# A change to a kernel

A Trainium2 kernel in raw Bass. Each change is traced through the code before it is run; then its result is given, and at the end why.

## The inputs

From the reference program:

~~~python
D_MODEL = 1024
BATCH = 1
SEQ = 512
DEPTH = 1
SSD_EXPAND = 2
D_INNER = SSD_EXPAND * D_MODEL
SSD_HEAD_DIM = 64
SSD_HEADS = D_INNER // SSD_HEAD_DIM
SSD_GROUPS = 4
SSD_HEADS_PER_GROUP = SSD_HEADS // SSD_GROUPS
D_STATE = 128
CONV_WIDTH = 4
CHUNK = 128
D_CONV = D_INNER + 2 * SSD_GROUPS * D_STATE
POOL_WIDTH = D_MODEL
POOL_WINDOWS = (2, 4, 8, 16)
POOL_GROUPS = len(POOL_WINDOWS)
POOL_GROUP_DIM = POOL_WIDTH // POOL_GROUPS
N_BRANCHES = 2
D_IN_PROJ = D_INNER + D_CONV + SSD_HEADS + POOL_WIDTH + N_BRANCHES * D_MODEL
N_EXPERTS = 32
TOP_K = 4
D_EXPERT = D_MODEL
SWIGLU_LIMIT = 7.0
SWIGLU_ALPHA = 1.702
MOE_BLOCK = 128
D_PLE = 256
EPS = 1e-6
kernel_name = "hybrid_ssd_pool_moe_block"
_drawn_inputs = setup_inputs
def setup_inputs(seed: int = 0) -> dict:
    key = jax.random.key(seed)
    ks = jax.random.split(key, 32)
    f32 = jnp.float32
    nrm = lambda k, shape, s: jax.random.normal(k, shape, f32) * s
    gain = lambda k, shape: 1.0 + 0.02 * jax.random.normal(k, shape, f32)
    dt_init = jnp.exp(jax.random.uniform(ks[7], (DEPTH, SSD_HEADS), f32, np.log(1e-3), np.log(1e-1)))
    return {
        "x": nrm(ks[0], (BATCH, SEQ, D_MODEL), 1.0),
        "p": nrm(ks[1], (DEPTH, BATCH, SEQ, D_PLE), 1.0),
        "mix_norm_g": gain(ks[2], (DEPTH, D_MODEL)),
        "w_in": nrm(ks[3], (DEPTH, D_MODEL, D_IN_PROJ), D_MODEL ** -0.5),
        "conv_w": nrm(ks[4], (DEPTH, CONV_WIDTH, D_CONV), CONV_WIDTH ** -0.5),
        "conv_b": nrm(ks[5], (DEPTH, D_CONV), 0.02),
        "dt_bias": dt_init + jnp.log(-jnp.expm1(-dt_init)),
        "a_log": jnp.log(jax.random.uniform(ks[8], (DEPTH, SSD_HEADS), f32, 1.0, 16.0)),
        "d_skip": gain(ks[9], (DEPTH, SSD_HEADS)),
        "ssd_norm_g": gain(ks[10], (DEPTH, D_INNER)),
        "w_ssd_out": nrm(ks[11], (DEPTH, D_INNER, D_MODEL), D_INNER ** -0.5),
        "pool_w": nrm(ks[12], (DEPTH, POOL_GROUPS, POOL_GROUP_DIM, POOL_GROUP_DIM), POOL_GROUP_DIM ** -0.5),
        "pool_scale": gain(ks[13], (DEPTH, POOL_WIDTH)),
        "w_mix_out": nrm(ks[14], (DEPTH, D_MODEL, D_MODEL), D_MODEL ** -0.5),
        "ffn_norm_g": gain(ks[15], (DEPTH, D_MODEL)),
        "w_router": nrm(ks[16], (DEPTH, D_MODEL, N_EXPERTS), D_MODEL ** -0.5),
        "b_router": nrm(ks[17], (DEPTH, N_EXPERTS), 0.01),
        "w_gate_up": nrm(ks[18], (DEPTH, N_EXPERTS, D_MODEL, 2 * D_EXPERT), D_MODEL ** -0.5),
        "b_gate_up": nrm(ks[19], (DEPTH, N_EXPERTS, 2 * D_EXPERT), 0.02),
        "w_down": nrm(ks[20], (DEPTH, N_EXPERTS, D_EXPERT, D_MODEL), D_EXPERT ** -0.5),
        "b_down": nrm(ks[21], (DEPTH, N_EXPERTS, D_MODEL), 0.02),
        "ple_norm_g": gain(ks[22], (DEPTH, D_MODEL)),
        "w_ple_gate": nrm(ks[23], (DEPTH, D_MODEL, D_MODEL), D_MODEL ** -0.5),
        "w_ple_proj": nrm(ks[24], (DEPTH, D_PLE, D_MODEL), D_PLE ** -0.5),
        "final_norm_g": gain(ks[25], (D_MODEL,)),
    }
def setup_inputs(seed=0):
    import zlib
    import numpy as np
    out = dict(_drawn_inputs(seed))
    spreads = {}
    factors = {'d_skip': 3.636,
     'b_router': 3.105,
     'b_gate_up': 6.429,
     'b_down': 7.399,
     'ple_norm_g': 46.752,
     'final_norm_g': 7.863}
    for name, (base, spread) in spreads.items():
        noise = np.random.default_rng([zlib.crc32(name.encode()), seed]).standard_normal(out[name].shape)
        drawn = base * np.exp(spread * noise) if base else spread * noise
        out[name] = __import__('jax').numpy.asarray(drawn.astype(out[name].dtype))
    for name, factor in factors.items():
        out[name] = (out[name] * factor).astype(out[name].dtype)
    return out
~~~

## The kernel

This version passes the check below. Parts that the changes do not touch are left out, as marked.

~~~python
import math
import numpy as np
from contextlib import ExitStack
import concourse.bass as bass
from concourse import mybir
F32 = mybir.dt.float32
BF16 = mybir.dt.bfloat16
I32 = mybir.dt.int32
U32 = mybir.dt.uint32
F32R = mybir.dt.float32r
ACT = mybir.ActivationFunctionType
ALU = mybir.AluOpType
AX = mybir.AxisListType
P = 128
SEQ = 512
CH = SEQ // P
DM = 1024
KD = DM // P
# ... lines 19 to 25 left out
CT = 24
EPS = 1e-6
NE = 32
TOPK = 4
PASSES = SEQ // P
# ... lines 31 to 39 stand in the diff
Z0, X0 = 0, DI
B0 = X0 + DI
# ... lines 42 to 44 left out
GS0 = U0 + DM
GP0 = GS0 + DM
# ... lines 47 to 51 left out
        self.eng, self.sem, self.n, self.base = eng, sem, 0, 0
# ... lines 53 to 99 left out
LAST_TILE |= {"M0": ("MO", 3, 1), "M1": ("MO", 3, 1), "PJ": ("PP", 3, 1)}
LOADS = weight_order()
# ... lines 102 to 108 stand in the diff
            final_norm_g, out):
    ctx = ExitStack()
    with ctx:
        top = [-(-nc.sbuf_base // 64) * 64]
        def here(name, shape, dt):
            off = top[0]
            top[0] = -(-(off + int(np.prod(shape[1:])) * mybir.dt.size(dt)) // 64) * 64
            assert top[0] <= nc.sbuf_usable_end, name
            return nc.alloc_sbuf_tensor_at(name, shape, dt, offset=off)
        def sem(name):
            return ctx.enter_context(nc.semaphore(name))
        ident = here("ident", [P, P], F32)
# ... lines 121 to 129 left out
        sel = here("sel", [3 * NE, NE], BF16)
        bparts = here("bparts", [3 * NE, 3 * DM], BF16)
# ... lines 132 to 134 left out
        tok_idx = here("tok_idx", [P, NE + 1], I32)
        dst_idx = here("dst_idx", [P, NE], I32)
# ... lines 137 to 165 left out
        X = here("X", [P, CH, DM], F32)
# ... lines 167 to 209 left out
        ring = [here(f"ring{i}", [P, 2 * DM], F32) for i in range(RING)]
        split_h = [here(f"split_h{i}", [P, 2 * DM], F32R) for i in range(SPLIT)]
        split_l = [here(f"split_l{i}", [P, 2 * DM], F32R) for i in range(SPLIT)]
# ... lines 213 to 221 stand in the diff
        experts_end = top[0]
        onehot = [here(f"onehot{i}", [P, CH, P], BF16) for i in range(2)]
        icur = here("icur", [P, 1], I32)
        dcur = here("dcur", [P, 1], I32)
        wpg = [here(f"wpg{i}", [P, KD, 512], F32) for i in range(2)]
# ... lines 227 to 236 left out
        x2 = [here(f"x2_{i}", [P, DM], F32) for i in range(CH)]
        h3 = [here(f"h3_{i}", [P, DM], F32) for i in range(2)]
        h3T = [here(f"h3T{i}", [P, KD, P], F32) for i in range(2)]
        ogain = here("ogain", [P, DM], F32)
        gt = [here(f"gt{i}", [P, DM], F32) for i in range(2)]
        junk3 = here("junk3", [P, DM], F32)
# ... lines 243 to 253 stand in the diff
        y_rows = nc.dram_tensor("y_rows", [ROWS, DM], F32, kind="Internal").ap()
        x_v = x[0].rearrange("(c p) d -> p c d", p=P)
        out_v = out[0].rearrange("(c p) d -> p c d", p=P)
        win_v = w_in[0].rearrange("(k p) f -> p k f", p=P)
        gates_v = win_v[:, :, GS0:GS0 + 2 * DM].rearrange("p k (s f) -> p k s f", s=2)
# ... lines 259 to 286 left out
        logits_mm, chosen_done, rank_mm = sem("logits_mm"), sem("chosen_done"), sem("rank_mm")
# ... lines 288 to 299 stand in the diff
                                                             (nc.sync, "sp"))}
# ... lines 301 to 305 left out
        ft_done, ft_free, pg_done, pg_read, o_done = sem("ft_done"), sem("ft_free"), sem("pg_done"), sem("pg_read"), sem("o_done")
# ... lines 307 to 325 left out
        def alone(eng):
            eng.sem_inc(passed[eng.engine], 1)
# ... lines 328 to 330 left out
                    "C": lambda: cT[g % 2][:, :]}[key[0]]()
# ... lines 332 to 339 stand in the diff
                with eng.If(rows > j * P):
# ... lines 341 to 343 left out
        def _(sp):
            for c in range(CH):
                sp.dma_start(X[:, c, :], x_v[:, c, :]).then_inc(x_loaded[c], 16)
            for dst, src in ((praw1[0:8, :], mix_norm_g[0]), (praw1[8:104, :], conv_w[0].rearrange("t f -> (t f)")),
                             (praw1[104:128, :], conv_b[0]), (praw2[0:8, :], pool_scale[0]),
                             (praw2[8:24, :], ssd_norm_g[0]), (praw2[24:32, :], ple_norm_g[0])):
                sp.dma_start(dst, src.rearrange("(r q) -> r q", q=P)).then_inc(par_loaded, 16)
            for dst, src in ((dtb, dt_bias), (aexp, a_log), (dsk, d_skip), (brt, b_router)):
                sp.dma_start(dst[:, :], src[0].partition_broadcast(P)).then_inc(par_loaded, 16)
            sp.dma_start(wr[:, :, :], w_router[0].rearrange("(k p) e -> p k e", p=P)).then_inc(par_loaded, 16)
            sp.dma_start(wdt[:, :, :], win_v[:, :, DT0:DT0 + HEADS]).then_inc(dtw_loaded, 16)
            for m in range(3):
                rows = slice(m * NE, m * NE + NE)
                sp.dma_start(braw[rows, 0:2 * DM], b_gate_up[0]).then_inc(bias_loaded, 16)
                sp.dma_start(braw[rows, 2 * DM:], b_down[0]).then_inc(bias_loaded, 16)
            def load(k, s):
# ... lines 360 to 362 left out
                if k[:2] == "BC":
                    v = full.rearrange("p (k s f) -> p s k f", k=KD, s=2)
                    for i, col in enumerate((B0, C0)):
                        sp.dma_start(v[:, i], win_v[:, :, col + n * P:col + n * P + P]).then_inc(w_loaded[s], 16)
                elif k == "PW":
                    v = full.rearrange("p (g i o) -> p g i o", g=4, i=2)
                    for g in range(4):
                        sp.dma_start(v[:, g], pool_w[0, g].rearrange("(i p) o -> p i o", p=P)).then_inc(w_loaded[s], 16)
# ... lines 371 to 376 left out
                elif k[0] == "G":
                    v = full.rearrange("p (k s f) -> p s k f", k=KD, s=2)
                    for i in range(2):
                        sp.dma_start(v[:, i], gates_v[:, :, i, n * 256:n * 256 + 256]).then_inc(w_loaded[s], 16)
                elif k[0] == "M":
                    sp.dma_start(half, wmo_v[:, :, n * 512:n * 512 + 512]).then_inc(w_loaded[s], 16)
                else:
                    col = {"X": X0, "Z": Z0, "U": U0}[k[0]] + n * 512
                    sp.dma_start(half, win_v[:, :, col:col + 512]).then_inc(w_loaded[s], 16)
            last = {}
            for k, s in LOADS:
                if s in last:
                    wait_proj(sp, LAST_TILE[last[s]])
                load(k, s)
                last[s] = k
            for c in range(CH):
                sp.wait_ge(h2_done, c + 1)
                sp.dma_start(h_rows[c * P:c * P + P, :], h2[:, c, :]).then_inc(rows_stored, 16)
                sp.dma_start(x1_rows[c * P:c * P + P, :], X[:, c, :]).then_inc(rows_stored, 16)
# ... lines 396 to 422 stand in the diff
            sp.wait_ge(route_done, 1)
            for j in passes(sp):
                weights(j)
            for c in range(CH):
                sp.dma_start(x2[c][:, :], x1_rows[c * P:c * P + P, :]).then_inc(x2_loaded[c], 16)
            sp.dma_start(ogain[:, :], final_norm_g.partition_broadcast(P)).then_inc(ogain_loaded, 16)
            sp.wait_ge(moe_end, 1)
            for c in range(CH):
                rows = y_rows[c * ROWS // CH:(c + 1) * ROWS // CH, :].rearrange("(p k) d -> p k d", k=TOPK)
                for k in range(TOPK):
                    sp.dma_start(yr[c][:, k, :], rows[:, k, :]).then_inc(yr_loaded[c][k], 16)
            for c in range(CH):
                sp.wait_ge(o_done, c + 1)
                sp.dma_start(out_v[:, c, :], o_sb[c % 2][:, :]).then_inc(out_stored[c % 2], 16)
            for i in range(2):
                sp.wait_ge(out_stored[i], 16 * CH // 2)
        @block.gpsimd
        def _(pool):
# ... lines 441 to 462 left out
            pool.sem_inc(consts_done, 1)
# ... lines 464 to 480 left out
            for s in range(GR * CH):
# ... lines 482 to 496 left out
                g.tensor_tensor(heads(xdd[:, :]), heads(xdt[:, :]), spread(dstate[:, c, hs]),
                                ALU.mult).then_inc(xd_done, 1)
                if s + 2 < GR * CH:
                    row_load(s + 2)
                if gg == GR - 1:
                    for i in range(2):
                        t = 2 * c + i
                        wait_proj_read(pool, ("U", c, i))
                        src, k = 0, 1
                        for n in range(c + 1):
                            dst = 1 + n % 2
# ... lines 508 to 511 left out
                            src, k = dst, 2 * k
# ... lines 513 to 518 left out
            def gather(m, col, steps):
                if not (isinstance(m, int) and m == 0):
                    pool.wait_ge(xg_loaded, 16 * m)
                    alone(pool)
                g.tensor_copy(icur[:, :], col).then_inc(idx_done, 1)
                pool.wait_ge(idx_done, steps)
                alone(pool)
                g.indirect_dma_start(out=xg[:, :], out_offset=None, in_=h_rows,
                                     in_offset=bass.IndirectOffsetOnAxis(ap=icur[:, 0:1], axis=0),
                                     bounds_check=SEQ - 1, oob_is_err=False
                                     ).then_inc(xg_loaded, 16)
            def scatter(n, col, steps):
                pool.wait_ge(y_evac, n + 2)
                alone(pool)
                g.tensor_copy(dcur[:, :], col).then_inc(idx_done, 1)
                pool.wait_ge(idx_done, steps)
                alone(pool)
                g.indirect_dma_start(out=y_rows, out_offset=bass.IndirectOffsetOnAxis(ap=dcur[:, 0:1], axis=0),
                                     in_=y_sb[:, :], in_offset=None, bounds_check=ROWS - 1,
                                     oob_is_err=False
                                     ).then_inc(y_stored, 16)
# ... lines 540 to 552 stand in the diff
            one_pass(0)
            pool.wait_ge(route_done, 1)
            for j in passes(pool):
                pool.wait_ge(et_done, j * PASS_T)
                one_pass(j)
            pool.wait_ge(y_stored, 16 * NE)
            pool.sem_inc(moe_end, 1)
        @block.scalar
        def _(act):
# ... lines 562 to 575 left out
            a.activation(dt_v[2][:], dt_v[1][:], ACT.Exp, scale=-1.0).then_inc(dt_exp, 1)
            act.wait_ge(dt_dve, 2)
            a.activation(dt_v[4][:], dt_v[3][:], ACT.Ln).then_inc(dt_log, 1)
            def silu(key):
                wait_proj_read(act, key)
                a.activation(conv_dst(key), acc[CONVN[key] % 2][:, :], ACT.Silu).then_inc(silu_done, 1)
            def tiles(keys):
                waiting = None
                for key in keys:
# ... lines 585 to 592 left out
                    else:
# ... lines 594 to 596 left out
                        a.activation(acc[CONVN[key] % 2][:, :], pb(key)[:, :], ACT.Identity,
                                     scale=par1[:, 8 + 3 * CT + n:9 + 3 * CT + n],
                                     bias=par1[:, 104 + n:105 + n]).then_inc(acc_init, 1)
# ... lines 600 to 669 left out
            for c in range(CH):
                for h in range(2):
                    key = ("PP", c, h)
                    wait_proj(act, key)
                    free_proj(a.activation(pp[:, c, h * 512:h * 512 + 512], pb(key)[:, :], ACT.Copy), key)
# ... lines 675 to 677 left out
            act.wait_ge(logits_mm, CH)
# ... lines 679 to 735 stand in the diff
                one_pass(j)
            act.wait_ge(moe_end, 1)
            for n, (part, c) in enumerate(LAST_ORDER):
                if part == 0:
# ... lines 740 to 747 stand in the diff
                a.activation(rstd[:, c:c + 1], rstd[:, c:c + 1], ACT.Sqrt).then_inc(f_sqrt, 1)
        @block.vector
        def _(dve):
            v = nc.vector
            step = Link(dve, dve_step)
            def mean_eps(dst, src, n):
                return v.tensor_scalar(dst, src, 1.0 / n, EPS, ALU.mult, ALU.add)
            dve.wait_ge(x_squares, CH)
            mean_eps(rstd[:, :], ss[:, :], DM).then_inc(ms_done, 1)
            dve.wait_ge(x_sqrt, 1)
            step(v.reciprocal(rstd[:, :], rstd[:, :]))
            for c in range(CH):
                v.tensor_scalar(xn[:, c, :], X[:, c, :], rstd[:, c:c + 1], None, ALU.mult).then_inc(xn_done, 1)
# ... lines 761 to 789 left out
            v.scalar_tensor_tensor(dta[:], dtt[:], -1.0, every(aexp), ALU.mult, ALU.mult).then_inc(dta_done, 1)
# ... lines 791 to 818 left out
            def y_out(gg):
                for c in range(CH):
                    scaled(("y", gg, c), yT[:, 4 * gg:4 * gg + 4, c * P:c * P + P], par2[:, 8 + 4 * gg:12 + 4 * gg])
# ... lines 822 to 937 left out
            def slots(j, base):
                link = Link(dve, slot_step)
                link.base = base
                with dve.Fori(0, NE // 2) as e:
                    for i in range(2):
                        n = j * NE + e * 2 + i
                        dve.wait_ge(onehot_used, n + 1)
                        v.tensor_tensor(onehot[i][:], slotrow[:, :].unsqueeze(1).to_broadcast([P, CH, P]),
                                        rankm[:, :, bass.ds(e * 2 + i, 1)].to_broadcast([P, CH, P]),
                                        ALU.is_equal).then_inc(onehot_done, 1)
                dve.wait_ge(onehot_used, j * NE + NE + 2)
                link(v.tensor_copy(slotv[:], sl_ps[:, 0:4 * NE].rearrange("p (e f) -> p e f", f=4)))
                tok, empty = rt[0][:, 0:NE], rt[1][:, 0:NE]
                link(v.tensor_tensor(tok, slotv[:, :, 0], slotv[:, :, 1], ALU.add))
                link(v.tensor_scalar(empty, slotv[:, :, 3], -1.0, 1.0, ALU.mult, ALU.add))
                link(v.scalar_tensor_tensor(tok_idx[:, 0:NE], empty, float(SEQ), tok, ALU.mult, ALU.add))
                link(v.scalar_tensor_tensor(tok, tok, float(TOPK), slotv[:, :, 2], ALU.mult, ALU.add))
# ... lines 955 to 1010 stand in the diff
                dve.wait_ge(y_free, j * NE + 1)
                v.tensor_scalar(rankm[:], rankm[:], float(-P), None, ALU.add).then_inc(slot_step, 1)
                dve.wait_ge(slot_step, j * (per_slots + 1))
                alone(dve)
# ... lines 1015 to 1018 left out
            def root(c, k):
                r = rstd[:, c:c + 1]
                dve.wait_ge(f_squares, k)
                mean_eps(r, ss[:, c:c + 1], DM).then_inc(f_ms, 1)
# ... lines 1023 to 1025 left out
            for n, (part, c) in enumerate(LAST_ORDER):
                xx = x2[c][:, :]
                if part == 0:
                    dve.wait_ge(x2_loaded[c], 16)
                    for k in range(TOPK):
                        dve.wait_ge(yr_loaded[c][k], 16)
                        o = v.scalar_tensor_tensor(xx, yr[c][:, k, :], wts[:, c, k:k + 1], xx, ALU.mult, ALU.add)
# ... lines 1033 to 1035 left out
                    r = root(c, n + 1)
                    v.tensor_scalar(h3[c % 2][:, :], xx, r, None, ALU.mult).then_inc(h3_done, 1)
# ... lines 1038 to 1044 stand in the diff
                dve.wait_ge(pg_read, c + 1)
                gate = gt[c % 2][:, :]
                step(v.tensor_tensor(gate, gate, pp[:, c, :], ALU.mult))
                v.tensor_tensor(xx, xx, gate, ALU.add).then_inc(x3_done, 1)
# ... lines 1049 to 1051 left out
                v.scalar_tensor_tensor(o_sb[c % 2][:, :], xx, r, ogain[:, :], ALU.mult, ALU.mult).then_inc(o_done, 1)
        @block.tensor
        def _(pe):
# ... lines 1055 to 1206 left out
                    o = t.matmul(rk_ps[:, c * NE:c * NE + NE], (strict if k == c else ones)[:, :], chosen[:, k, :],
                                 start=k == 0, stop=k == c)
# ... lines 1209 to 1268 stand in the diff
                with pe.Fori(0, NE // 2) as e:
                    for i in range(2):
                        pe.wait_ge(onehot_done, j * NE + e * 2 + i + 1)
                        for c in range(CH):
# ... lines 1273 to 1287 stand in the diff
            for h in range(2):
                wait_proj_read(pe, ("PP", CH - 1, h))
# ... lines 1290 to 1295 left out
            for c in range(CH):
                pe.wait_ge(h3_done, c + 1)
                for h in range(2):
# ... lines 1299 to 1312 stand in the diff
    from concourse.bass_utils import run_bass_kernel_spmd
    nc = bacc.Bacc("TRN2", target_bir_lowering=False, num_devices=1)
    arrays, args = {}, []
    for name in ("x", "p", "mix_norm_g", "w_in", "conv_w", "conv_b", "dt_bias", "a_log", "d_skip", "ssd_norm_g",
                 "w_ssd_out", "pool_w", "pool_scale", "w_mix_out", "ffn_norm_g", "w_router", "b_router",
                 "w_gate_up", "b_gate_up", "w_down", "b_down", "ple_norm_g", "w_ple_gate", "w_ple_proj",
# ... lines 1319 to 1326 left out
~~~

## The check

Each version is built for the chip and then run in the instruction-level simulator with its race detector on. The run must end, and the outputs must be finite and agree with the reference within bounds. A version can fail by a data race, a semaphore race, a deadlock, NaN or inf, wrong values, a read of memory that it has not written, or a refusal by the build. The simulator fills memory that was never written with NaN and refuses most reads of bytes that still belong to an earlier tile.

## Change 1, to the kernel above

~~~diff
--- before.py
+++ after.py
@@ -31,9 +31,7 @@
 CHUNKS = 12
 RING = 6
 SPLIT = 3
-AHEAD = 2
-STEPS = [(0, i) for i in range(AHEAD, 10)] + [(1, i) for i in range(AHEAD)] + [(0, 10), (0, 11)]
-LAST_STEPS = [s for s in STEPS if not s[0]]
+UP, DN = 8, 4
 ROWS = SEQ * TOPK
 LIMIT, ALPHA = 7.0, 1.702
 SILU_TOP = ALPHA * LIMIT / (1.0 + math.exp(-ALPHA * LIMIT))
@@ -102,7 +100,7 @@
 SLOT = dict(LOADS)
 DMAS = {k: 2 if k[0] in "BG" else 4 if k == "PW" else 1 for k, _ in LOADS}
 LOAD_COUNT = {k: 16 * sum(DMAS[j] for j, t in LOADS[:i + 1] if t == s) for i, (k, s) in enumerate(LOADS)}
-PASS_T = 2 + 4 * NE
+PASS_T = 2 * NE
 def program(nc, x, p, mix_norm_g, w_in, conv_w, conv_b, dt_bias, a_log, d_skip, ssd_norm_g,
             w_ssd_out, pool_w, pool_scale, w_mix_out, ffn_norm_g, w_router, b_router,
             w_gate_up, b_gate_up, w_down, b_down, ple_norm_g, w_ple_gate, w_ple_proj,
@@ -213,9 +211,9 @@
         xg = here("xg", [P, DM], F32)
         xgT_h = here("xgT_h", [P, KD, P], F32R)
         xgT_l = here("xgT_l", [P, KD, P], F32R)
-        up_sb = here("up_sb", [P, 512], F32)
-        sig_sb = here("sig_sb", [P, 512], F32)
-        act_sb = here("act_sb", [P, 2, 512], F32)
+        up_sb = here("up_sb", [P, DM], F32)
+        silu_sb = here("silu_sb", [P, DM], F32)
+        act_sb = here("act_sb", [P, DM], F32)
         actT_h = here("actT_h", [P, KD, P], F32R)
         actT_l = here("actT_l", [P, KD, P], F32R)
         y_sb = here("y_sb", [P, DM], F32)
@@ -243,11 +241,14 @@
         o_sb = [here(f"o_sb{i}", [P, DM], F32) for i in range(2)]
         yr = [here(f"yr{i}", [P, TOPK, DM], F32) for i in range(CH)]
         assert top[0] <= experts_end
-        bank = [ctx.enter_context(nc.psum_tensor(f"bank{i}", [P, 512], F32)) for i in range(8)]
+        gu_ps = ctx.enter_context(nc.psum_tensor("gu_ps", [P, 2 * DM], F32))
+        et_ps = ctx.enter_context(nc.psum_tensor("et_ps", [P, DM], F32))
+        dn_ps = ctx.enter_context(nc.psum_tensor("dn_ps", [P, DM], F32))
+        bank = [t[:, i * 512:i * 512 + 512] for t, n in ((gu_ps, 4), (et_ps, 2), (dn_ps, 2)) for i in range(n)]
         pbank, tbank = bank[0:2], bank[2:4]
         cb_ps, yd_ps, yo_ps, st_ps = bank[4:8]
         lg_ps, rk_ps, cn_ps = bank[4], bank[5], bank[6]
-        gu_ps, et_ps, dn_ps, sl_ps = bank[0:4], bank[4:6], bank[6:8], bank[7]
+        sl_ps = bank[7]
         acum_rows = nc.dram_tensor("acum_rows", [HEADS, SEQ], F32, kind="Internal").ap()
         x1_rows = nc.dram_tensor("x1_rows", [SEQ, DM], F32, kind="Internal").ap()
         h_rows = nc.dram_tensor("h_rows", [SEQ, DM], F32, kind="Internal").ap()
@@ -288,12 +289,12 @@
         slot_step = sem("slot_step")
         route_in, route_exp, route_done = sem("route_in"), sem("route_exp"), sem("route_done")
         onehot_done, onehot_used, slots_done = sem("onehot_done"), sem("onehot_used"), sem("slots_done")
-        silu_gate, up_read = sem("silu_gate"), sem("up_read")
         e_loaded = [sem(f"e_loaded{i}") for i in range(RING)]
         hi_done, lo_done, et_hi = sem("hi_done"), sem("lo_done"), sem("et_hi")
         chunk_used, xg_loaded = sem("chunk_used"), sem("xg_loaded")
         et_done, et_free = sem("et_done"), sem("et_free")
-        act_done, y_evac, y_stored = sem("act_done"), sem("y_evac"), sem("y_stored")
+        silu_gate, up_read, act_done = sem("silu_gate"), sem("up_read"), sem("act_done")
+        y_evac, y_stored = sem("y_evac"), sem("y_stored")
         idx_done = sem("idx_done")
         y_free = sem("y_free")
         passed = {e.engine: sem(f"passed_{n}") for e, n in ((nc.gpsimd, "pool"), (nc.tensor, "pe"), (nc.vector, "dve"),
@@ -332,8 +333,10 @@
         def conv_tile(key):
             g = key[1]
             return {"X": 4 * g + (key[2] if len(key) > 2 else 0), "B": 16 + g, "C": 20 + g}[key[0]]
-        def raw_loaded(n, q):
-            return (n * (CHUNKS // RING) + (AHEAD + q) // RING + 1) * 32
+        def chunk_at(j, e, i):
+            return j * NE * CHUNKS + e * CHUNKS + UP + i
+        def raw_loaded(j, e, i):
+            return (j * (NE * CHUNKS // RING) + e * (CHUNKS // RING) + (UP + i) // RING + 1) * 16
         def passes(eng):
             with eng.Fori(1, PASSES) as j:
                 rows = eng.value_load(maxcount[0:1, 0:1], min_val=0, max_val=SEQ)
@@ -396,27 +399,26 @@
             sp.wait_ge(rows_stored, 16 * 2 * CH)
             sp.wait_ge(logits_mm, CH)
             wait_proj(sp, ("PP", CH - 1, 1))
-            def chunk(n, q, e, i):
-                h, r, slot = i // 4, i % 4, (AHEAD + q) % RING
-                sp.wait_ge(lo_done, n * CHUNKS + AHEAD + q + 1)
-                for k in range(2):
-                    rows = slice((2 * r + k) * P, (2 * r + k + 1) * P)
-                    if h < 2:
-                        src = w_gate_up[0, bass.ds(e, 1), rows, :].rearrange(
-                            "o p (s h f) -> (o p) s h f", s=2, h=2)[:, :, h, :]
-                        dst = ring[slot][:, k * DM:k * DM + DM].rearrange("p (s f) -> p s f", s=2)
-                    else:
-                        src = w_down[0, bass.ds(e, 1), rows, :].rearrange("o p f -> (o p) f")
-                        dst = ring[slot][:, k * DM:k * DM + DM]
-                    sp.dma_start(dst, src).then_inc(e_loaded[slot], 16)
+            def gate_up(j, e, i, of, k):
+                slot = (UP + i) % RING
+                sp.wait_ge(lo_done, chunk_at(j, e, i) + 1)
+                src = w_gate_up[0, bass.ds(of, 1), k * P:k * P + P, :].rearrange("o p f -> (o p) f")
+                sp.dma_start(ring[slot][:, :], src).then_inc(e_loaded[slot], 16)
+            def down(j, e, i, of, r):
+                slot = (UP + i) % RING
+                sp.wait_ge(lo_done, chunk_at(j, e, i) + 1)
+                src = w_down[0, bass.ds(of, 1), 2 * r * P:(2 * r + 2) * P, :].rearrange("o (k p) f -> (o p) k f", p=P)
+                sp.dma_start(ring[slot][:, :].rearrange("p (k f) -> p k f", k=2), src).then_inc(e_loaded[slot], 16)
             def weights(j):
-                for i in range(AHEAD):
-                    chunk(j * NE, i - AHEAD, 0, i)
+                for k in range(UP):
+                    gate_up(j, 0, k - UP, 0, k)
                 with sp.Fori(0, NE - 1) as e:
-                    for q, (later, i) in enumerate(STEPS):
-                        chunk(j * NE + e, q, e + later, i)
-                for q, (later, i) in enumerate(LAST_STEPS):
-                    chunk(j * NE + NE - 1, q, NE - 1, i)
+                    for k in range(UP):
+                        gate_up(j, e, k, e + 1, k)
+                    for r in range(DN):
+                        down(j, e, UP + r, e, r)
+                for r in range(DN):
+                    down(j, NE - 1, r, NE - 1, r)
                 sp.wait_ge(lo_done, (j + 1) * NE * CHUNKS + RING)
                 alone(sp)
             weights(0)
@@ -540,13 +542,19 @@
                 pool.wait_ge(y_stored, 16 * n + 16)
                 pool.sem_inc(y_free, 1)
             def one_pass(j):
-                m0, k0 = j * (NE + 1), j * (2 * NE + 1)
+                m0, k0, t0 = j * NE, j * 2 * NE, j * PASS_T
                 pool.wait_ge(slots_done, j + 1)
                 gather(m0, tok_idx[:, 0:1], k0 + 1)
-                with pool.Fori(0, NE) as e:
-                    pool.wait_ge(et_done, j * PASS_T + 2 + e * 4)
-                    gather(m0 + e + 1, tok_idx[:, bass.ds(e + 1, 1)], k0 + 2 + e * 2)
-                    scatter(j * NE + e, dst_idx[:, bass.ds(e, 1)], k0 + 3 + e * 2)
+                pool.wait_ge(et_done, t0 + 1)
+                gather(m0 + 1, tok_idx[:, 1:2], k0 + 2)
+                pool.wait_ge(et_done, t0 + 2)
+                gather(m0 + 2, tok_idx[:, 2:3], k0 + 3)
+                with pool.Fori(0, NE - 3) as e:
+                    pool.wait_ge(et_done, t0 + e * 2 + 4)
+                    gather(m0 + e + 3, tok_idx[:, bass.ds(e + 3, 1)], k0 + e * 2 + 4)
+                    scatter(j * NE + e, dst_idx[:, bass.ds(e, 1)], k0 + e * 2 + 5)
+                for e in range(NE - 3, NE):
+                    scatter(j * NE + e, dst_idx[:, e:e + 1], k0 + NE + e + 1)
             pool.sem_inc(y_free, 1)
             pool.wait_ge(rows_stored, 16 * 2 * CH)
             step(g.memset(xg[:, :], 0.0))
@@ -679,57 +687,57 @@
             act.wait_ge(h2_done, CH)
             for h in range(2):
                 act.dma_start(wpg[h][:, :, :], wpg_v[:, :, h * 512:h * 512 + 512]).then_inc(pg_loaded, 16)
-            def evacuate(u, b, dst, scale=1.0):
-                act.wait_ge(et_done, u + 1)
-                a.activation(dst, et_ps[b][:, :].rearrange("p (k t) -> p k t", k=4), ACT.Copy, scale=scale
+            def turned_high(t, dst, scale=1.0):
+                act.wait_ge(et_done, t + 1)
+                a.activation(dst[:, :, :], et_ps[:, :].rearrange("p (k t) -> p k t", k=KD), ACT.Copy, scale=scale
                              ).then_inc(et_hi, 1)
-            def high(n, q):
-                s = AHEAD + q
-                act.wait_ge(e_loaded[s % RING], raw_loaded(n, q))
-                act.wait_ge(chunk_used, n * CHUNKS + s + CHUNKS - SPLIT + 1)
+            def high(j, e, i):
+                at, s = chunk_at(j, e, i), UP + i
+                act.wait_ge(e_loaded[s % RING], raw_loaded(j, e, i))
+                act.wait_ge(chunk_used, at + CHUNKS - SPLIT + 1)
                 a.activation(split_h[s % SPLIT][:, :], ring[s % RING][:, :], ACT.Copy).then_inc(hi_done, 1)
-            def gate(n, h):
-                act.wait_ge(chunk_used, n * CHUNKS + CHUNKS + 4 * h + 4)
-                act.wait_ge(act_done, 2 * n + h + 1)
-                a.activation(sig_sb[:, :], gu_ps[2 * h][:, :], ACT.Silu, scale=ALPHA).then_inc(silu_gate, 1)
+            def gate(j, e, i, n):
+                act.wait_ge(chunk_used, chunk_at(j, e, i) + CHUNKS + 1)
+                act.wait_ge(act_done, n + 1)
+                a.activation(silu_sb[:, :], gu_ps[:, 0:DM], ACT.Silu, scale=ALPHA).then_inc(silu_gate, 1)
+            def y_out(j, e, i, n):
+                act.wait_ge(chunk_used, chunk_at(j, e, i) + CHUNKS + 1)
+                act.wait_ge(y_free, n + 1)
+                a.activation(y_sb[:, :], dn_ps[:, :], ACT.Copy).then_inc(y_evac, 1)
             def one_pass(j):
-                u0, n0 = j * PASS_T, j * NE
-                for q in range(-AHEAD, 1):
-                    high(n0, q)
-                for h in range(2):
-                    evacuate(u0 + h, h, xgT_h[:, 4 * h:4 * h + 4, :])
-                for q in range(1, 5):
-                    high(n0, q)
+                t0, n0 = j * PASS_T, j * NE
+                for i in range(3):
+                    high(j, 0, i - UP)
+                turned_high(t0, xgT_h)
+                for i in range(3, UP + 2):
+                    high(j, 0, i - UP)
+                gate(j, 0, -1, n0)
+                high(j, 0, 2)
+                turned_high(t0 + 1, xgT_h)
+                high(j, 0, 3)
+                turned_high(t0 + 2, actT_h, 1.0 / ALPHA)
+                for i in range(4, 10):
+                    high(j, 0, i)
                 def expert(e, more):
-                    n, u = n0 + e, u0 + 2 + e * 4
-                    gate(n, 0)
-                    high(n, 5)
-                    high(n, 6)
-                    evacuate(u, 0, actT_h[:, 0:4, :], 1.0 / ALPHA)
-                    high(n, 7)
-                    gate(n, 1)
-                    for h in range(2):
-                        evacuate(u + 1 + h, 1 - h, xgT_h[:, 4 * h:4 * h + 4, :])
-                    high(n, 8)
-                    high(n, 9)
+                    gate(j, e, UP - 1, n0 + e + 1)
+                    high(j, e, 10)
+                    high(j, e, 11)
                     if more:
-                        high(n, 10)
-                    evacuate(u + 3, 1, actT_h[:, 4:8, :], 1.0 / ALPHA)
+                        turned_high(t0 + 3 + e * 2, xgT_h)
+                    for i in range(12, 15):
+                        high(j, e, i)
+                    y_out(j, e, 11, n0 + e)
                     if more:
-                        for q in range(11, 15):
-                            high(n, q)
-                    act.wait_ge(chunk_used, n * CHUNKS + CHUNKS + AHEAD + len(STEPS if more else LAST_STEPS))
-                    act.wait_ge(y_free, n + 1)
-                    a.activation(y_sb[:, 0:512], dn_ps[0][:, :], ACT.Copy)
-                    a.activation(y_sb[:, 512:], dn_ps[1][:, :], ACT.Copy).then_inc(y_evac, 1)
-                    if more:
-                        high(n + 1, 3)
-                        high(n + 1, 4)
-                with act.Fori(0, NE - 1) as e:
+                        high(j, e, 15)
+                    turned_high(t0 + 4 + e * 2 - (not more), actT_h, 1.0 / ALPHA)
+                    for i in range(16, 22) if more else (15,):
+                        high(j, e, i)
+                with act.Fori(0, NE - 2) as e:
                     expert(e, True)
-                expert(NE - 1, False)
+                expert(NE - 2, False)
+                y_out(j, NE - 1, 3, n0 + NE - 1)
+            act.sem_inc(silu_gate, 1)
             act.sem_inc(y_evac, 1)
-            act.sem_inc(silu_gate, 2)
             one_pass(0)
             act.wait_ge(route_done, 1)
             for j in passes(act):
@@ -740,8 +748,8 @@
                     act.wait_ge(x2_done, c + 1)
                 else:
                     act.wait_ge(pg_done, c + 1)
-                    a.activation(gt[c % 2][:, 0:512], gu_ps[2 * (c % 2)][:, :], ACT.Sigmoid)
-                    a.activation(gt[c % 2][:, 512:], gu_ps[2 * (c % 2) + 1][:, :], ACT.Sigmoid).then_inc(pg_read, 1)
+                    a.activation(gt[c % 2][:, 0:512], bank[2 * (c % 2)][:, :], ACT.Sigmoid)
+                    a.activation(gt[c % 2][:, 512:], bank[2 * (c % 2) + 1][:, :], ACT.Sigmoid).then_inc(pg_read, 1)
                     act.wait_ge(x3_done, c + 1)
                 a.activation(junk3[:, :], x2[c][:, :], ACT.Square, accum_out=ss[:, c:c + 1]).then_inc(f_squares, 1)
                 act.wait_ge(f_ms, n + 1)
@@ -955,56 +963,54 @@
                 v.scalar_tensor_tensor(dst_idx[:, :], empty, float(ROWS), tok, ALU.mult, ALU.add
                                        ).then_inc(slots_done, 1)
                 return link.n
-            def activate(n, h):
-                dve.wait_ge(chunk_used, n * CHUNKS + CHUNKS + 4 * h + 4)
-                v.tensor_scalar(up_sb[:, :], gu_ps[2 * h + 1][:, :], 1.0 + LIMIT, 1.0 - LIMIT, ALU.min, ALU.max
+            def up(j, e, i, n):
+                dve.wait_ge(chunk_used, chunk_at(j, e, i) + CHUNKS + 1)
+                v.tensor_scalar(up_sb[:, :], gu_ps[:, DM:], 1.0 + LIMIT, 1.0 - LIMIT, ALU.min, ALU.max
                                 ).then_inc(up_read, 1)
-                dve.wait_ge(up_read, 2 * n + h + 3)
-                dve.wait_ge(silu_gate, 2 * n + h + 3)
-                v.scalar_tensor_tensor(act_sb[:, h, :], sig_sb[:, :], SILU_TOP, up_sb[:, :], ALU.min, ALU.mult
+                dve.wait_ge(up_read, n + 2)
+                dve.wait_ge(silu_gate, n + 2)
+                v.scalar_tensor_tensor(act_sb[:, :], silu_sb[:, :], SILU_TOP, up_sb[:, :], ALU.min, ALU.mult
                                        ).then_inc(act_done, 1)
-            def low(n, q):
-                s = AHEAD + q
-                dve.wait_ge(hi_done, n * CHUNKS + s + 1)
+            def low(j, e, i):
+                at, s = chunk_at(j, e, i), UP + i
+                dve.wait_ge(hi_done, at + 1)
                 v.tensor_tensor(split_l[s % SPLIT][:, :], ring[s % RING][:, :], split_h[s % SPLIT][:, :].bitcast(F32),
                                 ALU.subtract).then_inc(lo_done, 1)
-            def evacuate(u, b, dst, high_part, scale=1.0):
-                dve.wait_ge(et_hi, u + 1)
-                v.scalar_tensor_tensor(dst, et_ps[b][:, :].rearrange("p (k t) -> p k t", k=4), scale,
-                                       high_part.bitcast(F32), ALU.mult, ALU.subtract).then_inc(et_free, 1)
+            def turned_low(t, dst, high_part, scale=1.0):
+                dve.wait_ge(et_hi, t + 1)
+                v.scalar_tensor_tensor(dst[:, :, :], et_ps[:, :].rearrange("p (k t) -> p k t", k=KD), scale,
+                                       high_part[:, :, :].bitcast(F32), ALU.mult, ALU.subtract).then_inc(et_free, 1)
             def one_pass(j):
-                u0, n0 = j * PASS_T, j * NE
-                for q in range(-AHEAD, 1):
-                    low(n0, q)
-                for h in range(2):
-                    evacuate(u0 + h, h, xgT_l[:, 4 * h:4 * h + 4, :], xgT_h[:, 4 * h:4 * h + 4, :])
-                for q in range(1, 3):
-                    low(n0, q)
+                t0, n0 = j * PASS_T, j * NE
+                for i in range(3):
+                    low(j, 0, i - UP)
+                turned_low(t0, xgT_l, xgT_h)
+                for i in range(3, UP + 2):
+                    low(j, 0, i - UP)
+                up(j, 0, -1, n0)
+                low(j, 0, 2)
+                turned_low(t0 + 1, xgT_l, xgT_h)
+                low(j, 0, 3)
+                turned_low(t0 + 2, actT_l, actT_h, 1.0 / ALPHA)
+                for i in range(4, 10):
+                    low(j, 0, i)
                 def expert(e, more):
-                    n, u = n0 + e, u0 + 2 + e * 4
-                    low(n, 3)
-                    activate(n, 0)
-                    for q in range(4, 7):
-                        low(n, q)
-                    evacuate(u, 0, actT_l[:, 0:4, :], actT_h[:, 0:4, :], 1.0 / ALPHA)
-                    low(n, 7)
-                    activate(n, 1)
-                    for h in range(2):
-                        evacuate(u + 1 + h, 1 - h, xgT_l[:, 4 * h:4 * h + 4, :], xgT_h[:, 4 * h:4 * h + 4, :])
-                    low(n, 8)
-                    low(n, 9)
+                    up(j, e, UP - 1, n0 + e + 1)
+                    low(j, e, 10)
+                    low(j, e, 11)
                     if more:
-                        low(n, 10)
-                    evacuate(u + 3, 1, actT_l[:, 4:8, :], actT_h[:, 4:8, :], 1.0 / ALPHA)
-                    if more:
-                        for q in range(11, 15):
-                            low(n, q)
-                with dve.Fori(0, NE - 1) as e:
+                        turned_low(t0 + 3 + e * 2, xgT_l, xgT_h)
+                    for i in range(12, 15 + more):
+                        low(j, e, i)
+                    turned_low(t0 + 4 + e * 2 - (not more), actT_l, actT_h, 1.0 / ALPHA)
+                    for i in range(16, 22) if more else (15,):
+                        low(j, e, i)
+                with dve.Fori(0, NE - 2) as e:
                     expert(e, True)
-                expert(NE - 1, False)
+                expert(NE - 2, False)
+            dve.sem_inc(act_done, 1)
             dve.sem_inc(lo_done, RING)
-            dve.sem_inc(act_done, 1)
-            dve.sem_inc(up_read, 2)
+            dve.sem_inc(up_read, 1)
             per_slots = slots(0, 0)
             one_pass(0)
             for j in passes(dve):
@@ -1038,7 +1044,7 @@
                     for h in range(2):
                         dve.wait_ge(ft_done, 2 * c + h + 1)
                         v.tensor_tensor(h3T[c % 2][:, 4 * h:4 * h + 4, :],
-                                        et_ps[h][:, :].rearrange("p (k t) -> p k t", k=4),
+                                        bank[4 + h][:, :].rearrange("p (k t) -> p k t", k=4),
                                         par2[:, 24 + 4 * h:28 + 4 * h].unsqueeze(2).to_broadcast([P, 4, P]),
                                         ALU.mult).then_inc(ft_free, 1)
                     continue
@@ -1209,60 +1215,73 @@
             for c in range(CH):
                 o = t.matmul(cn_ps[:, 0:NE], ones[:, :], chosen[:, c, :], start=c == 0, stop=c == CH - 1)
             o.then_inc(rank_mm, 1)
-            def turn(u, b, blocks):
-                pe.wait_ge(et_free, u + 1)
-                for n, k in enumerate(blocks):
-                    o = t.transpose(et_ps[b][:, n * P:n * P + P], k, ident[:, :])
+            def turn(t_n, blocks):
+                pe.wait_ge(et_free, t_n + 1)
+                for k in range(KD):
+                    o = t.transpose(et_ps[:, k * P:k * P + P], blocks[:, k * P:k * P + P], ident[:, :])
                 o.then_inc(et_done, 1)
-            def bias(bnk, e, col):
-                t.matmul(bnk[:, :], sel[:, bass.ds(e, 1)].to_broadcast([3 * NE, P]), bparts[:, col:col + 512],
+            def bias(out, e, col):
+                t.matmul(out, sel[:, bass.ds(e, 1)].to_broadcast([3 * NE, P]), bparts[:, col:col + 512],
                          start=True, stop=False)
-            def products(n, q, i):
-                s = AHEAD + q
-                pe.wait_ge(lo_done, n * CHUNKS + s + RING + 1)
-                wh, wl = (w[s % SPLIT][:, :].rearrange("p (k s f) -> p k s f", k=2, s=2) for w in (split_h, split_l))
-                rows_h, rows_l = (xgT_h, xgT_l) if i < 8 else (actT_h, actT_l)
-                banks = (gu_ps[0:2], gu_ps[2:4], dn_ps)[i // 4]
+            def gate_up(j, e, i, k):
+                at, s = chunk_at(j, e, i), (UP + i) % SPLIT
+                pe.wait_ge(hi_done, at + 1)
+                for x in (xgT_h, xgT_l):
+                    for b in range(4):
+                        t.matmul(gu_ps[:, b * 512:b * 512 + 512], x[:, k, :], split_h[s][:, b * 512:b * 512 + 512],
+                                 start=False, stop=False)
+                pe.wait_ge(lo_done, at + RING + 1)
+                for b in range(4):
+                    o = t.matmul(gu_ps[:, b * 512:b * 512 + 512], xgT_h[:, k, :], split_l[s][:, b * 512:b * 512 + 512],
+                                 start=False, stop=k == KD - 1)
+                o.then_inc(chunk_used, 1)
+            def down(j, e, i, r):
+                at, s = chunk_at(j, e, i), (UP + i) % SPLIT
+                pe.wait_ge(hi_done, at + 1)
                 for k in range(2):
-                    for x, w in ((rows_h, wh), (rows_h, wl), (rows_l, wh)):
+                    for x in (actT_h, actT_l):
                         for b in range(2):
-                            o = t.matmul(banks[b][:, :], x[:, 2 * i % 8 + k, :], w[:, k, b, :], start=False,
-                                         stop=i % 4 == 3 and k == 1 and x is rows_l)
+                            t.matmul(dn_ps[:, b * 512:b * 512 + 512], x[:, 2 * r + k, :],
+                                     split_h[s][:, k * DM + b * 512:k * DM + b * 512 + 512], start=False, stop=False)
+                pe.wait_ge(lo_done, at + RING + 1)
+                for k in range(2):
+                    for b in range(2):
+                        o = t.matmul(dn_ps[:, b * 512:b * 512 + 512], actT_h[:, 2 * r + k, :],
+                                     split_l[s][:, k * DM + b * 512:k * DM + b * 512 + 512], start=False,
+                                     stop=r == DN - 1 and k == 1)
                 o.then_inc(chunk_used, 1)
-            def rows_in(u, first, m):
+            def rows_in(t_n, m):
                 pe.wait_ge(xg_loaded, 16 * m + 16)
-                for h in range(2):
-                    turn(u + h, (first + h) % 2, [xg[:, (4 * h + k) * P:(4 * h + k + 1) * P] for k in range(4)])
-            def gate_bias(n, e, h):
-                pe.wait_ge(up_read, 2 * n + h + 1)
-                pe.wait_ge(silu_gate, 2 * n + h + 1)
+                turn(t_n, xg)
+            def gate_up_bias(n, e):
+                pe.wait_ge(up_read, n + 1)
+                pe.wait_ge(silu_gate, n + 1)
+                for b in range(4):
+                    bias(gu_ps[:, b * 512:b * 512 + 512], e, b * 512)
+            def down_bias(n, e):
+                pe.wait_ge(y_evac, n + 1)
                 for b in range(2):
-                    bias(gu_ps[2 * h + b], e, b * DM + h * 512)
+                    bias(dn_ps[:, b * 512:b * 512 + 512], e, 2 * DM + b * 512)
+            def act_in(t_n, n):
+                pe.wait_ge(act_done, n + 2)
+                turn(t_n, act_sb)
             def expert(j, e, more):
-                n, u = j * NE + e, j * PASS_T + 2 + e * 4
-                for q, (later, i) in enumerate(STEPS if more else LAST_STEPS):
-                    if (later, i) == (0, 4):
-                        gate_bias(n, e, 1)
-                    if (later, i) == (0, 6):
-                        pe.wait_ge(act_done, 2 * n + 2)
-                        turn(u, 0, [act_sb[:, 0, k * P:k * P + P] for k in range(4)])
-                    if (later, i) == (0, 8):
-                        rows_in(u + 1, 1, j * (NE + 1) + e + 1)
-                        pe.wait_ge(y_evac, n + 1)
-                        for b in range(2):
-                            bias(dn_ps[b], e, 2 * DM + b * 512)
-                        pe.wait_ge(et_free, u + 3)
-                    if i == 9:
-                        products(n, q, i)
-                        pe.wait_ge(act_done, 2 * n + 3)
-                        turn(u + 3, 1, [act_sb[:, 1, k * P:k * P + P] for k in range(4)])
-                        continue
-                    if (later, i) == (1, 0):
-                        gate_bias(n + 1, e + 1, 0)
-                        pe.wait_ge(et_free, u + 5)
-                    if (later, i) == (0, 10):
-                        pe.wait_ge(et_free, u + 6)
-                    products(n, q, i)
+                n, t0 = j * NE + e, j * PASS_T + 2 + e * 2
+                gate_up_bias(n + 1, e + 1)
+                pe.wait_ge(et_free, t0 + 1)
+                for k in range(2):
+                    gate_up(j, e, k, k)
+                act_in(t0, n)
+                for k in range(2, UP):
+                    gate_up(j, e, k, k)
+                down_bias(n, e)
+                pe.wait_ge(et_free, t0 + 2)
+                for r in range(2):
+                    down(j, e, UP + r, r)
+                if more:
+                    rows_in(t0 + 1, j * NE + e + 2)
+                for r in range(2, DN):
+                    down(j, e, UP + r, r)
             def one_pass(j):
                 pe.wait_ge(y_evac, j * NE + 1)
                 alone(pe)
@@ -1273,15 +1292,25 @@
                             o = t.matmul(sl_ps[:, bass.ds((e * 2 + i) * 4, 4)], onehot[i][:, c, :],
                                          tokv[:, c, bass.ds(e * 2 + i, 1), :].squeeze(1), start=c == 0, stop=c == CH - 1)
                         o.then_inc(onehot_used, 1)
-                rows_in(j * PASS_T, 0, j * (NE + 1))
-                gate_bias(j * NE, 0, 0)
-                pe.wait_ge(et_free, j * PASS_T + 4)
-                for i in range(AHEAD):
-                    products(j * NE, i - AHEAD, i)
-                with pe.Fori(0, NE - 1) as e:
+                t0, n0 = j * PASS_T, j * NE
+                rows_in(t0, n0)
+                gate_up_bias(n0, 0)
+                pe.wait_ge(et_free, t0 + 2)
+                for k in range(UP):
+                    gate_up(j, 0, k - UP, k)
+                rows_in(t0 + 1, n0 + 1)
+                pe.wait_ge(et_free, t0 + 3)
+                alone(pe)
+                with pe.Fori(0, NE - 2) as e:
                     expert(j, e, True)
-                expert(j, NE - 1, False)
-            pe.sem_inc(et_free, 2)
+                expert(j, NE - 2, False)
+                t_last = t0 + 2 * NE - 1
+                act_in(t_last, n0 + NE - 1)
+                down_bias(n0 + NE - 1, NE - 1)
+                pe.wait_ge(et_free, t_last + 2)
+                for r in range(DN):
+                    down(j, NE - 1, r, r)
+            pe.sem_inc(et_free, 1)
             pe.sem_inc(onehot_used, 2)
             pe.sem_inc(chunk_used, CHUNKS)
             pe.wait_ge(route_done, 1)
@@ -1299,14 +1328,14 @@
                     if c:
                         pe.wait_ge(ft_free, 2 * c - 1 + h)
                     for k in range(4):
-                        o = t.transpose(et_ps[h][:, k * P:k * P + P], h3[c % 2][:, (4 * h + k) * P:(4 * h + k + 1) * P], ident[:, :])
+                        o = t.transpose(et_ps[:, (4 * h + k) * P:(4 * h + k + 1) * P], h3[c % 2][:, (4 * h + k) * P:(4 * h + k + 1) * P], ident[:, :])
                     o.then_inc(ft_done, 1)
                 pe.wait_ge(ft_free, 2 * c + 2)
                 if c >= 2:
                     pe.wait_ge(pg_read, c - 1)
                 for h in range(2):
                     for k in range(KD):
-                        o = t.matmul(gu_ps[2 * (c % 2) + h][:, :], h3T[c % 2][:, k, :], wpg[h][:, k, :], start=k == 0, stop=k == KD - 1)
+                        o = t.matmul(bank[2 * (c % 2) + h][:, :], h3T[c % 2][:, k, :], wpg[h][:, k, :], start=k == 0, stop=k == KD - 1)
                 o.then_inc(pg_done, 1)
 def kernel(**inputs):
     import concourse.bacc as bacc
~~~

### Trace

1. Hunks in order.
   - Constants: `UP, DN = 8, 4` replace the step lists. `PASS_T = 2 * NE` = 64.
   - SBUF: `up_sb` and `silu_sb` become [P, 1024]; `act_sb` becomes [P, 1024], the same bytes.
   - PSUM: `gu_ps` (banks 0-3), `et_ps` (4-5) and `dn_ps` (6-7) become whole tensors, with `bank` as slices. `sl_ps` stays bank 7.
   - Semaphores: the same names with new counts; `silu_gate`, `up_read` and `et_free` are seeded with 1 instead of 2.
   - SP: one DMA per chunk, so 16 per `e_loaded`.
   - Pool: 32 gathers per pass, running ahead of the scatters.
   - ACT, DVE, PE: gate/up of expert e+1 interleaves with down of expert e.
   - Tail: `bank[...]` and `et_ps[...]` slices replace the old lists.

2. Does every engine use one chunk numbering? `chunk_at` is 384j + 12e + 8 + i.
   - SP issues chunks 0..7, then for e = 0..30 gate/up i = 0..7 (12e+8..12e+15) and down i = 8..11 (12e+16..12e+19). The tail is `down(j, NE - 1, r, NE - 1, r)`: 380..383. Expert 30's last chunk is 379, so there are 384 in all.
   - PE follows the same order.
   - ACT and DVE do 0..9 and then 10, 11; then 12..17 (i = 4..9). Each `expert(e, True)` does i = 10..21, twelve chunks. `expert(30, False)` does i = 10..15, chunks 378..383.

   The numbering agrees.

3. Are ring and split slots guarded? `raw_loaded` at chunk 0 is (0+0+1)*16 = 16; at chunk 20 (e=1, i=0) it is (2+1+1)*16 = 64, the fourth load of slot 2 (2, 8, 14, 20). SP waits `lo_done` for at+1, seeded with 6, so chunk at-6 has been subtracted, and `low` follows `high`. `high` waits `chunk_used` for at+10, seeded with 12, so chunk at-3 has left both split buffers. PE waits `hi_done` at+1, then `lo_done` at+7. Every count lands on the intended producer.

4. Transpose numbering. Rows 0 and 1 are t = 0, 1; act e is 2+2e; rows e+2 is 3+2e up to e = 29, t = 61; act 30 is 62; `t_last` is 63. ACT/DVE `expert(29)` uses 61 and 62, and `expert(30, False)` uses 4+60-1 = 63. `turn` waits `et_free` t+1, which with seed 1 means all earlier turns are read. PE's wait before `gate_up` of expert e+1 is `t0 + 1` = 3+2e, covering t up to 2e+1, the rows of e+1. `down` waits 2+2e+2, covering act e. The 64 turns match `PASS_T`.

5. Can the interleaving deadlock? First trips:
   - PE runs chunks 0..7, needing highs 0..7. ACT's third-ahead limit allows 8, 9 and then `gate(j, 0, -1, n0)`, which waits 12+8 = 20.
   - ACT's chunk 10 needs chunk 7, done. `turned_high(t0 + 1)` needs `rows_in(1)`, which follows chunk 7.
   - ACT's chunk 11 needs chunk 8. PE gets there after the bias, which needs `up_read` 2 and `silu_gate` 2, and after evacuation 1. DVE has run `up` and `turned_low(t0 + 1)` by then.
   - Act 0 turns after chunk 9 and ACT evacuates it next; chunks 12..17 follow.

   Steady trip e=0: gate 1 waits chunk 15; high 19 needs 16. Turn 3 comes after chunk 17. Highs 20..22 need 17..19, then `y_out` needs 19. High 23 needs chunk 20, which needs up 1, silu 1 and evacuation 3, all earlier on DVE and ACT. Turn 4 follows chunk 21, and high 24 needs 21. No cycle.

   Last trip: high 383 needs chunk 380, which needs evacuation 63 and `y_evac` 32. ACT puts both before `high(j, e, 15)`. That closes.

6. Pool counts. The loop waits `t0 + e * 2 + 4`, so turns through 2e+3, the rows of e+2, are out of `xg` before gather e+3. Index steps are k0+1..3, then 2e+4 and 2e+5, ending at 61 for e = 28; the tail gives 32+29+1 = 62 through 64. With k0 = 64j the next pass starts right. Gathers are 32 per pass and `rows_in` asks for m = e+2 up to 31. `y_evac` for scatter n is n+2, seeded with 1. Scatter e does not depend on `y_out` e+1, so the `y_free` chain cannot jam.

7. Can DVE write act n+1 into `act_sb` while PE still transposes act n? `act_in` for n sits before `gate_up` k = 2..7, and `up` for n+1 waits for chunk i=7 of that expert. The Trainium skill's TensorE page says matmuls complete in program order, so the transposes have read it. `silu_sb` is guarded by `act_wait_ge`'s equivalent, `act.wait_ge(act_done, n + 1)`.

8. PSUM collisions. Silu reads `gu_ps[:, 0:DM]` (banks 0-1) while DVE reads `gu_ps[:, DM:]` (2-3): disjoint. PE's next bias waits for both. In the expert passes DVE reads `et_ps` only after `et_hi`. `dn_ps` bias waits `y_evac` n+1. `sl_ps` in bank 7 is copied before `slots_done`, hence before the first gather and the first `down_bias`. Multi-bank ACT/DVE reads are allowed: the skill's advanced page says one instruction may read several banks. Each gate/up, down and bias matmul still writes 512 columns.

9. Correction to step 7's wording: the guard is exactly the quoted wait on `act_done`, seeded by `dve.sem_inc(act_done, 1)`.

10. Are xgT and actT overwritten early? Rows e+2 turn after all gate/up of e+1; act e+1 turns after the last down of e. Both orders are PE program order feeding `et_done`. They hold.

11. Values. Ring columns 0..1023 are gate and 1024..2047 up, matching the bias `b * 512` and both readers. Down view `"o (k p) f -> (o p) k f"` pairs with `actT_h[:, 2 * r + k, :]`. Each bank begins with `start=True` bias; the last low product carries the stop. h*h, l*h and h*l are all kept.

12. Build points. Growth is 4 KiB per partition; left-out allocations prevent a total. `- (not more)` subtracts a bool from an index expression, an integer in Python. `bank` entries are now slices indexed again, as other views here are. The added `alone(pe)` merely increments PE's `passed` semaphore.

13. Forecast: no count is found out of step. The riskiest access is the single `act_sb`, closed by `dve.wait_ge(chunk_used, chunk_at(j, e, i) + CHUNKS + 1)`. What remains is the space not visible. A pass is expected.

Verdict before the run: it passes the check (chance of passing: 83 in 100).

### Result

The version passed the check. It also gave the right result on a Trainium2 chip.

## Why change 1 passed

A near version deadlocked:

~~~text
DeadlockException: Deadlock detected!
simulate(): machine quiescent with 9 timeline(s) still parked — deadlock:
  Core 0: PE waits for DVE, DVE waits for ACT, ACT waits for PE.
  The program has branches, so an instruction said to be still to come may never run.
  Core 0: PE is stuck at I-6003 (EventSemaphore, just before kernel.py:1245): et_free (Sem185) is 64 and must be >= 65. DVE I-3266 (TensorScalarPtr, kernel.py:981) would add 1, but comes 1 instruction after I-3264, where DVE is stuck; 6 more instructions would add to it.
[cut]
~~~

From that version to this one:

~~~diff
--- before.py
+++ after.py
@@ -728,9 +728,9 @@
                         high(j, e, i)
                     y_out(j, e, 11, n0 + e)
-                    high(j, e, 15)
+                    if more:
+                        high(j, e, 15)
                     turned_high(t0 + 4 + e * 2 - (not more), actT_h, 1.0 / ALPHA)
-                    if more:
-                        for i in range(16, 22):
-                            high(j, e, i)
+                    for i in range(16, 22) if more else (15,):
+                        high(j, e, i)
                 with act.Fori(0, NE - 2) as e:
                     expert(e, True)
@@ -1001,10 +1001,9 @@
                     if more:
                         turned_low(t0 + 3 + e * 2, xgT_l, xgT_h)
-                    for i in range(12, 16):
+                    for i in range(12, 15 + more):
                         low(j, e, i)
                     turned_low(t0 + 4 + e * 2 - (not more), actT_l, actT_h, 1.0 / ALPHA)
-                    if more:
-                        for i in range(16, 22):
-                            low(j, e, i)
+                    for i in range(16, 22) if more else (15,):
+                        low(j, e, i)
                 with dve.Fori(0, NE - 2) as e:
                     expert(e, True)
~~~

The place most easily broken is the end of a pass, in `expert(NE - 2, False)`. Chunk 383 is the last down chunk of expert 31. Its `high` waits `chunk_used` for 383 + 10 = 393. With the seed of 12, that means PE has finished chunk 380. PE reaches chunk 380 only after `pe.wait_ge(et_free, t_last + 2)`, which is 65: the seed plus evacuations 0 to 63. So evacuation 63 must precede chunk 383 on both ACT and DVE.

Two pairs of lines keep that order. ACT has `if more:` around `high(j, e, 15)` and then `for i in range(16, 22) if more else (15,):` after `turned_high`. DVE has `range(12, 15 + more)` and the same late `(15,)` after `turned_low`.

The near version placed chunk 383 ahead of evacuation 63 on both engines. PE stopped with `et_free` "is 64 and must be >= 65", on first-pass numbers. DVE's stop is likely the `hi_done` wait (384) of its `low`, and ACT's likely the `chunk_used` wait of its `high`; the printed message gives DVE's instruction number, I-3264, but names neither wait's semaphore. By the code, reordering one engine alone would leave the cycle (not run). The deciding rule is that each engine's stream is in order and a wait blocks it; the message shows this for DVE, whose add to `et_free` comes after the instruction where it is stuck.

The trace in hindsight. The forecast was right. Step 5 decided it: "high 383 needs chunk 380, which needs evacuation 63 and `y_evac` 32" is exactly where the near version stopped. Step 5 did leave one half unstated: `et_free` is incremented by DVE's `turned_low`, so the order `turned_low`, `low` 15 is as necessary as ACT's `turned_high` before `high` 15. The garbled guard in step 7 is corrected in step 9.

Step 12's space doubt rested on left-out allocations, and its reading of `alone` on a function whose following lines are not printed. The result settles that the build accepts the space, the sliced `bank` views and the bool in the index.

To carry over. When a software pipeline with a split look-ahead is reordered, trace the peeled last trip separately on every engine: a look-ahead item that waits on a consumer must come after the evacuation that consumer needs, on both the high and the low engine.
